# A change to a kernel

A Trainium2 kernel in raw Bass. Each change is traced through the code before it is run; then its result is given, and at the end why.

## The inputs

From the reference program:

~~~python
D_MODEL = 1024
BATCH = 1
SEQ = 256
DEPTH = 1
MIX_WIDTH = D_MODEL
POOL_WIDTH = MIX_WIDTH // 2
POOL_WINDOWS = (2, 4, 8, 16)
N_POOL_GROUPS = len(POOL_WINDOWS)
POOL_GROUP_DIM = POOL_WIDTH // N_POOL_GROUPS
ATTN_WIDTH = MIX_WIDTH - POOL_WIDTH
HEAD_DIM = 64
N_ATTN_HEADS = ATTN_WIDTH // HEAD_DIM
DILATED_BRANCHES = ((128, 1), (512, 4), (2048, 16))
ATTN_BLOCK = 128
IN_WIDTH = POOL_WIDTH + 3 * ATTN_WIDTH
N_REL_BUCKETS = 32
REL_MAX_EXACT = N_REL_BUCKETS // 2
REL_MAX_DISTANCE = 2048
N_EXPERTS = 32
TOP_K = 4
D_EXPERT = D_MODEL
SWIGLU_LIMIT = 7.0
SWIGLU_ALPHA = 1.702
MOE_BLOCK = 128
PLE_DIM = 256
NORM_EPS = 1e-6
NEG_INF = -1e30
DEPTH_2 = 2
EPS = 1e-6
ROPE_THETA = 10000.0
NEG_INF_2 = -1e30
D_FF = 2816
N_BRANCH = 3
MIX_WIDTH_2 = 512
MLA_HEADS = 8
MLA_Q_RANK = 256
MLA_KV_RANK = 128
MLA_NOPE = 64
MLA_ROPE = 32
MLA_V = 64
MLA_QK = MLA_NOPE + MLA_ROPE
ATTN_BLOCK_Q = 128
GDN_HEADS = 4
GDN_DK = 128
GDN_DV = 128
GDN_CONV = 4
GDN_CHUNK = 64
MOBA_HEADS = 8
def setup_inputs(seed=0):
    out = dict(first_inputs(seed))
    for name, value in second_inputs(seed + 1).items():
        if name != "x":
            out[name + "_2"] = value
    return out
def setup_inputs(seed=0):
    import zlib
    import numpy as np
    out = dict(_drawn_inputs(seed))
    spreads = {}
    factors = {'b_gate_up': 8.0,
     'b_down': 8.0,
     'g_ple': 5.631,
     'ffa_norm_2': 4.241,
     'mix_norm_2': 3.331,
     'mla_cq_norm_2': 8.0,
     'mla_ckv_norm_2': 8.0,
     'mla_q_norm_2': 8.0,
     'mla_k_norm_2': 8.0,
     'gdn_out_norm_2': 7.176,
     'moba_q_norm_2': 8.0,
     'moba_k_norm_2': 8.0,
     'ffb_norm_2': 5.158}
    for name, (base, spread) in spreads.items():
        noise = np.random.default_rng([zlib.crc32(name.encode()), seed]).standard_normal(out[name].shape)
        drawn = base * np.exp(spread * noise) if base else spread * noise
        out[name] = jnp.asarray(drawn.astype(out[name].dtype))
    for name, factor in factors.items():
        out[name] = (out[name] * factor).astype(out[name].dtype)
    return out
~~~

## The kernel

This version passes the check below. Parts that the changes do not touch are left out, as marked.

~~~python
import concourse.bass as bass
from concourse import mybir
from concourse.alu_op_type import AluOpType as ALU
from contextlib import ExitStack, contextmanager
from itertools import chain
import numpy as np
F32 = mybir.dt.float32
I32 = mybir.dt.int32
F32R = mybir.dt.float32r
ACT = mybir.ActivationFunctionType
AX = mybir.AxisListType
P = 128
S, D = 256, 1024
NT, KC = S // P, D // P
EPS = 1e-6
NEG = -1e30
H, V = 8, 64
# ... lines 18 to 20 left out
UNIT = 4096
SLOTS, EXTRA_SLOTS = 6, 2
# ... lines 23 to 51 left out
    at, out = 0, {}
# ... lines 53 to 57 left out
CONST = columns([("ident", P), ("ones", P), ("tri", P), ("after_mask", P), ("causal", 2 * P), ("levels", 7 * P), ("cos16", 32),
# ... lines 59 to 63 left out
SILU_TMP, STATS, SCRATCH = 2048, 18804, 19172
# ... lines 65 to 75 left out
        self.count, self.at = list(start), {}
    def add(self, key, bank):
        self.at[key] = (bank, self.count[bank])
        self.count[bank] += 1
class Core:
    def __init__(self, nc, ctx):
# ... lines 82 to 85 left out
        self.const = sb("const", [P, CONST["all"][1]])
        self.fvec = sb("fvec", [P, FVEC["all"][1]])
        self.lvec = sb("lvec", [P, LVEC["all"][1]])
        self.scratch = sb("scratch", [P, SCRATCH])
        self.bank = [ctx.enter_context(nc.psum_tensor(f"bank{b}", [P, 512], F32)) for b in range(8)]
        sem = lambda name: ctx.enter_context(nc.semaphore(name))
        self.arrived = [sem(f"weights_arrived{i}") for i in range(SLOTS + EXTRA_SLOTS)]
# ... lines 93 to 101 left out
        self.ring = [sb(f"ring{i}", [P, UNIT]) for i in range(SLOTS)] + [self.s(at, UNIT) for at in PLE_W]
        self.hT = sb("hT", [P, KC, S])
# ... lines 104 to 109 left out
    def c(self, name, w=None):
        a, b = CONST[name]
        return self.const[:, a:b]
    def f(self, name):
        a, b = FVEC[name]
        return self.fvec[:, a:b]
# ... lines 116 to 118 left out
    def s(self, at, *shape):
        n = int(np.prod(shape))
        v = self.scratch[:, at:at + n]
        if len(shape) == 1:
            return v
        names = "abcd"[:len(shape)]
        return v.rearrange(f"p ({' '.join(names)}) -> p {' '.join(names)}", **dict(zip(names, shape)))
# ... lines 126 to 129 left out
        self.part, self.uses = part, self.parts[part]
# ... lines 131 to 142 left out
    def sem(self, name):
        return self.named("layer" if self.part in range(LAYERS) else self.part, name)
    def at(self, name, n):
        before = self.part * LAYER_COUNT[name] if self.part in range(LAYERS) else 0
        return self.sem(name), n + before if before else n
    def shared(self, name):
        return self.named("shared", name)
    def claim(self, pe, key):
        b, k = self.uses.at[key]
        assert self.claimed[b] == k, key
        self.claimed[b] += 1
        if k:
            pe.wait_ge(self.bank_free[b], k)
        return self.bank[b], self.bank_full[b]
# ... lines 157 to 165 left out
    def filled(self, eng, key):
        b, k = self.uses.at[key]
        eng.wait_ge(self.bank_full[b], k + 1)
        return self.bank[b], self.bank_free[b]
    def evacuated(self, eng, *keys):
        for key in keys:
            b, k = self.uses.at[key]
            eng.wait_ge(self.bank_free[b], k + 1)
def part(bank, *shape):
    n = int(np.prod(shape))
    names = "abc"[:len(shape)]
    return bank[:, 0:n].rearrange(f"p ({' '.join(names)}) -> p {' '.join(names)}", **dict(zip(names, shape)))
# ... lines 178 to 183 left out
def rstd_dve(k, dve, link, v, mean, n):
    link(k.nc.vector.tensor_scalar(v, v, mean, EPS, ALU.mult, ALU.add))
    k.nc.vector.reciprocal(v, v).then_inc(k.sem("inverse_variance"), 1)
    dve.wait_ge(*k.at("rstd_ready", n + 1))
def rstd_act(k, act, v, n):
    act.wait_ge(*k.at("inverse_variance", n + 1))
    k.nc.scalar.activation(v, v, ACT.Sqrt).then_inc(k.sem("rstd_ready"), 1)
def bc(ap, shape):
    return ap.to_broadcast(shape)
def norm_uses(uses, n, banks=(0, 1, 2, 3)):
    for t in range(NT):
        for half in range(2):
            uses.add(("norm", n, t, half), banks[2 * t + half])
def norm_act(k, act, n, x_ready=None, power=0):
    nc, st = k.nc, k.s(STATS, SCRATCH - STATS)
    if x_ready is not None:
        act.wait_ge(*x_ready)
    for t in range(NT):
        nc.scalar.activation(k.h[:, t, :], k.x[:, t, :], ACT.Square, accum_out=st[:, t:t + 1]).then_inc(k.sem("ss_ready"), 1)
    rstd_act(k, act, st[:, 0:2], power)
def norm_dve(k, dve, link, n, gain, power=0):
    nc, st = k.nc, k.s(STATS, SCRATCH - STATS)
    dve.wait_ge(*k.at("ss_ready", 2 * (n + 1)))
    rstd_dve(k, dve, link, st[:, 0:2], 1.0 / D, power)
    for t in range(NT):
        nc.vector.tensor_scalar(k.h[:, t, :], k.x[:, t, :], st[:, t:t + 1], None, ALU.mult).then_inc(k.sem("h_ready"), 1)
    for half in range(2):
        for t in range(NT):
            b, free = k.filled(dve, ("norm", n, t, half))
            nc.vector.tensor_tensor(k.hT[:, 4 * half:4 * half + 4, t * P:(t + 1) * P], part(b, 4, P),
                                    bc(gain[:, 4 * half:4 * half + 4].unsqueeze(2), [P, 4, P]), ALU.mult).then_inc(free, 1)
def norm_pe(k, pe, n):
    nc = k.nc
    for half in range(2):
        for t in range(NT):
            if half == 0:
                pe.wait_ge(*k.at("h_ready", 2 * n + t + 1))
            b, full = k.claim(pe, ("norm", n, t, half))
            for j in range(4):
                c = 4 * half + j
                last = nc.tensor.transpose(b[:, j * P:(j + 1) * P], k.h[:, t, c * P:(c + 1) * P], k.c("ident"))
            last.then_inc(full, 1)
def hT_written(k, eng, n, halves=(0, 1)):
    k.evacuated(eng, *[("norm", n, t, half) for t in range(NT) for half in halves])
# ... lines 228 to 235 left out
    for half in range(2):
# ... lines 237 to 260 left out
                    last = nc.tensor.transpose(b[0:d, j * P:(j + 1) * P], a.qk[:, row, :], k.c("ident"))
# ... lines 262 to 284 left out
                    last = nc.tensor.transpose(b[:, at:at + P], a.prob[t][:, h, c * P:(c + 1) * P], k.c("ident"))
            last.then_inc(full, 1)
    for t in range(NT):
        b, full = k.claim(pe, ("oT", n, t))
# ... lines 289 to 295 left out
def attn_act(k, act, a):
# ... lines 297 to 303 left out
    for t in range(NT):
        for h in range(H):
            act.wait_ge(*k.at("max_ready", 8 * n + 4 * t + h // 2 + 1))
            nc.scalar.activation(a.prob[t][:, h, :], a.prob[t][:, h, :], ACT.Exp, bias=a.st[:, 8 * t + h:8 * t + h + 1],
                                 accum_out=a.st[:, 16 + 8 * t + h:17 + 8 * t + h]).then_inc(k.sem("prob_ready"), 1)
# ... lines 309 to 317 left out
        b, free = k.filled(dve, ("score", n, t, pair))
# ... lines 319 to 339 left out
        b, free = k.filled(dve, ("oT", n, t))
# ... lines 341 to 346 left out
def rows_pe(k, pe, key, w, lhsT, cols, chunks=KC):
    for t in range(NT):
        b, full = k.claim(pe, key + (t,))
        for c in range(chunks):
            last = k.nc.tensor.matmul(b[:, 0:cols], lhsT[:, c, t * P:(t + 1) * P], w[:, c, 0:cols],
                                      start=(c == 0), stop=(c == chunks - 1))
        last.then_inc(full, 1)
    return last
def half_at(k, half):
    return k.part * len(HALVES) + AT[half]
class Splits:
    def __init__(self, k, eng):
        self.k, self.eng, self.done = k, eng, 0
    def to(self, end):
# ... lines 361 to 367 left out
    if half[0] in ("ffn0", "ffn1"):
# ... lines 369 to 389 left out
    layer, at = divmod(i, len(HALVES))
# ... lines 391 to 399 left out
def hi_act(k, act, i):
    if i >= SPLIT_SLOTS:
        act.wait_ge(*half_read(k, i - SPLIT_SLOTS))
    for n, at in pieces(i):
        act.wait_ge(k.later_arrived[n % RAW_SLOTS], 16 * (n // RAW_SLOTS + 1))
        k.nc.scalar.copy(k.w[0][i % SPLIT_SLOTS][:, at], k.raw[n % RAW_SLOTS][:, 0:at.stop - at.start]).then_inc(k.shared("weights_hi"), 1)
def lo_pool(k, pool, i):
    for n, at in pieces(i):
# ... lines 408 to 422 left out
        b, full = k.claim(pe, key)
# ... lines 424 to 435 left out
    for h, half in enumerate(halves):
        w = weights_pe(k, pe, half, 512)
        for t, (b, full) in enumerate(banks):
# ... lines 439 to 448 left out
        for half in range(2):
# ... lines 450 to 452 left out
def lnorm_square(k, act, n, t, half):
    st, at = k.s(STATS, 8), columns_half(half)
    k.nc.scalar.activation(k.h[:, t, at], k.x[:, t, at], ACT.Square, accum_out=st[:, 2 * t + half:2 * t + half + 1])\
        .then_inc(k.sem("ss_ready"), 1)
# ... lines 457 to 460 left out
def lnorm_hi(k, act, n, t, half):
    b, _free = k.filled(act, ("norm", n, t, half))
    k.nc.scalar.copy(k.hT2[0][:, 4 * half:4 * half + 4, t * P:(t + 1) * P], part(b, 4, P)).then_inc(k.sem("hT_hi"), 1)
def lnorm_variance(k, dve, link, n, t):
    V_, st = k.nc.vector, k.s(STATS, 8)
    first, second = st[:, 2 * t:2 * t + 1], st[:, 2 * t + 1:2 * t + 2]
    dve.wait_ge(*k.at("ss_ready", 4 * n + 2 * t + 2))
    link(V_.tensor_scalar(first, first, 1.0 / D, EPS, ALU.mult, ALU.add))
    link(V_.scalar_tensor_tensor(out=first, in0=second, scalar=1.0 / D, in1=first, op0=ALU.mult, op1=ALU.add))
    V_.reciprocal(first, first).then_inc(k.sem("variance_inverse"), 1)
def lnorm_h(k, dve, n, t, half):
    v, at = k.s(STATS, 8)[:, 2 * t:2 * t + 1], columns_half(half)
# ... lines 473 to 478 left out
    b, free = k.filled(dve, ("norm", n, t, half))
# ... lines 480 to 483 left out
    for half in range(2):
        pe.wait_ge(*k.at("h_ready", 4 * n + 2 * t + half + 1))
        b, full = k.claim(pe, ("norm", n, t, half))
        for j in range(4):
            c = 4 * half + j
            last = k.nc.tensor.transpose(b[:, j * P:(j + 1) * P], k.h[:, t, c * P:(c + 1) * P], k.c("ident"))
# ... lines 490 to 517 left out
def lnorm_dve(k, dve, link, n, evacuate, last_first=False):
# ... lines 519 to 538 left out
    for t, half in lo_order(n)[done:]:
# ... lines 540 to 554 left out
        for g, (b, full) in enumerate(banks):
# ... lines 556 to 603 left out
        b, free = k.filled(act, ("gate", n, u))
        k.nc.scalar.activation(silu[:, u % 2, :], b[:, :], ACT.Silu).then_inc(free, 1)
        k.evacuated(act, ("up", n, u))
        at = 2 * u % 12
# ... lines 608 to 615 left out
        b, free = k.filled(dve, ("up", n, u))
# ... lines 617 to 624 left out
    b, free = k.filled(dve, ("ffn_out", n, t, v))
# ... lines 626 to 633 left out
        at = (A_QK, D_QK)[n]
# ... lines 635 to 643 left out
        self.half = (16, 32)[n]
# ... lines 645 to 650 left out
def rope_tables_dve(k, a):
    V_ = k.nc.vector
    for q in range(2):
        gain = k.lv((("q_norm", "k_norm"), ("moba_q", "moba_k"))[a.n][q])
# ... lines 655 to 673 left out
    b, full, _free = k.borrow(dve, ("rope", a.n, 0))
# ... lines 675 to 678 left out
def rope_dve(k, dve, link, a, g):
# ... lines 680 to 684 left out
    rows = a.qk.rearrange("p (r h) d -> p r h d", h=H)[:, r0:r1]
    x1, x2 = rows[:, :, :, a.rope_at:a.rope_at + a.half], rows[:, :, :, a.rope_at + a.half:a.rope_at + 2 * a.half]
    c1, s2, c2, s1 = (bc(table[:, j, r0:r1].unsqueeze(2), [P, r1 - r0, H, a.half]) for j in range(4))
    first = V_.tensor_tensor(tmp[0], x1, s1, ALU.mult)
# ... lines 689 to 693 left out
    last = V_.tensor_tensor(x2, x2, c2, ALU.mult)
# ... lines 695 to 710 left out
def moba_act(k, act, a, i):
    for t in range(NT):
        b, free = k.filled(act, ("moba", i, t))
        to = a.v[:, t] if i == 2 else a.qk[:, (i * NT + t) * H:(i * NT + t + 1) * H, :]
        k.nc.scalar.copy(to, part(b, H, 64)).then_inc(free, 1)
# ... lines 716 to 726 left out
        for half in range(2):
# ... lines 728 to 730 left out
                last = k.nc.tensor.transpose(b[0:a.d, j * P:(j + 1) * P], a.qk[:, row, :], k.c("ident"))
            last.then_inc(full, 1)
def transposed_act(k, act, a):
    act.wait_ge(*k.at("q_scale", 1))
    for q, t in QKT:
        for half in range(2):
            b, free = k.filled(act, ("qkT", a.n, q, t, half))
            to = a.qkT[0:a.d, q, 4 * half:4 * half + 4, t * P:(t + 1) * P]
            if a.n == 0 and q == 0:
                k.nc.scalar.activation(to, part(b, 4, P)[0:a.d], ACT.Identity, scale=k.s(T_SMALL, 1)[0:a.d]).then_inc(free, 1)
            else:
                k.nc.scalar.copy(to, part(b, 4, P)[0:a.d]).then_inc(free, 1)
# ... lines 743 to 760 left out
    b, free = k.filled(dve, ("score", a.n, t, g))
# ... lines 762 to 767 left out
def probs_act(k, act, a, t):
    for h in range(H):
        act.wait_ge(*k.at("max_ready", max_count(a, t, h)))
        m = 8 * t + h
        k.nc.scalar.activation(a.prob[t][:, h, :], a.prob[t][:, h, :], ACT.Exp, bias=a.st[:, m:m + 1],
                               accum_out=a.st[:, 16 + m:17 + m]).then_inc(k.sem("prob_ready"), 1)
# ... lines 774 to 793 left out
        b, full = k.claim(pe, ("pT", a.n, t, g))
# ... lines 795 to 799 left out
                last = k.nc.tensor.transpose(b[:, at:at + P], a.prob[t][:, h, c * P:(c + 1) * P], k.c("ident"))
# ... lines 801 to 804 left out
        b, free = k.filled(act, ("pT", a.n, t, g))
# ... lines 806 to 809 left out
        b, full = k.claim(pe, ("oT", a.n, t))
# ... lines 811 to 819 left out
        b, free = k.filled(dve, ("oT", a.n, t))
# ... lines 821 to 830 left out
        self.P = k.s(A_QK + 2048, NT, GH, P)
# ... lines 832 to 849 left out
        last = nc.tensor.matmul(b[:, h * P:(h + 1) * P], lhsT[:, h, :], rhs[:, h, :], start=True, stop=True)
# ... lines 851 to 858 left out
        last = k.nc.scalar.activation(G.cv[:, c, :], b[:, j * S:(j + 1) * S], ACT.Identity, scale=conv[:, c, 3:4])
# ... lines 860 to 863 left out
    b, free = k.filled(dve, ("raw", i, pair))
# ... lines 865 to 881 left out
def gate_logits_act(k, act):
# ... lines 883 to 886 left out
    nc.scalar.activation(G.beta, G.b_in, ACT.Tanh, scale=0.5)
    act.wait_ge(*k.at("ex_ready", 1))
    nc.scalar.activation(G.ln, G.ex, ACT.Ln, bias=1.0).then_inc(k.sem("softplus"), 1)
def gate_logits_dve(k, dve, link):
# ... lines 891 to 894 left out
    link(V_.scalar_tensor_tensor(out=G.xa, in0=G.xa, scalar=0.0, in1=G.ln, op0=ALU.max, op1=ALU.add))
    V_.tensor_tensor(G.g, G.xa, bc(G.eal.unsqueeze(1), [P, NT, GH]), ALU.mult).then_inc(k.sem("g_ready"), 1)
# ... lines 897 to 900 left out
def heads(ap):
    return bc(ap.unsqueeze(2), [P, GH, P])
def same(k, name):
    return bc(k.c(name).unsqueeze(1), [P, GH, P])
def decay_pe(k, pe):
    G, nc = Gdn(k), k.nc
    b, full = k.claim(pe, ("gc",))
# ... lines 908 to 913 left out
        b, full = k.claim(pe, ("gcB", t))
# ... lines 915 to 917 left out
    b, free = k.filled(dve, ("gc",))
# ... lines 919 to 922 left out
        b, free = k.filled(dve, ("gcB", t))
# ... lines 924 to 935 left out
def lengths_act(k, act):
    G, nc = Gdn(k), k.nc
    act.wait_ge(*k.at("conv_silu", 2))
    for i in range(2):
        nc.scalar.activation(G.sq[:, 4 * i:4 * i + 4, :], G.cv[:, 4 * i:4 * i + 4, :], ACT.Square).then_inc(k.sem("sq_ready"), 1)
def lengths_pe(k, pe):
    G, nc = Gdn(k), k.nc
    b, full = k.claim(pe, ("ss",))
# ... lines 944 to 949 left out
def lengths_dve(k, dve, link):
    G, V_ = Gdn(k), k.nc.vector
    b, free = k.filled(dve, ("ss",))
# ... lines 953 to 957 left out
    for t in range(NT):
        ins = V_.tensor_tensor(G.bdiag[:, t], same(k, "ident"), heads(G.beta2[:, t, :]), ALU.mult)
# ... lines 960 to 969 left out
        b, full = k.claim(pe, (name, t))
# ... lines 971 to 977 left out
        b, full = k.claim(pe, ("betaB", t))
        nc.tensor.matmul(b[:, :], k.c("ones"), G.bdiag[:, t, :, :], start=True, stop=True).then_inc(full, 1)
def turned_pe(k, pe):
    G, nc = Gdn(k), k.nc
    pe.wait_ge(*k.at("conv_silu", 3))
    for key, c0, t in ((("vT", 0), 8, 0), (("vT", 1), 8, 1), (("kdec",), GH, 0)):
        b, full = k.claim(pe, key)
        for h in range(GH):
            last = nc.tensor.transpose(b[:, h * P:(h + 1) * P], G.cv[:, c0 + h, t * P:(t + 1) * P], k.c("ident"))
        last.then_inc(full, 1)
def turned_act(k, act):
    G, nc = Gdn(k), k.nc
    for t in range(NT):
        b, free = k.filled(act, ("vT", t))
        nc.scalar.copy(G.v[:, t], part(b, GH, P)).then_inc(free, 1)
# ... lines 993 to 995 left out
    b, free = k.filled(dve, ("kdec",))
# ... lines 997 to 1001 left out
        b, free = k.filled(dve, ("KK", t))
        V_.tensor_tensor(G.m[:, t], part(b, GH, P), G.decay[:, t], ALU.mult).then_inc(free, 1)
    for t in range(NT):
        b, free = k.filled(dve, ("QK", t))
        V_.tensor_tensor(G.qk[:, t], part(b, GH, P), G.decay[:, t], ALU.mult).then_inc(free, 1)
def lower_dve(k, dve, link):
    G, V_ = Gdn(k), k.nc.vector
    for t in range(NT):
        b, free = k.filled(dve, ("betaB", t))
        k.evacuated(dve, ("KK", t))
        V_.tensor_tensor(G.m[:, t], part(b, GH, P), G.m[:, t], ALU.mult).then_inc(free, 1)
    first = bc(k.c("levels")[:, 0:P].unsqueeze(1), [P, GH, P])
# ... lines 1014 to 1017 left out
    for t in range(NT):
        V_.tensor_tensor(G.XT[:, t], same(k, "ident"), G.XT[:, t], ALU.subtract).then_inc(k.sem("xt_ready"), 1)
def first_level_pe(k, pe):
    G, nc = Gdn(k), k.nc
    for t in range(NT):
        b, full = k.claim(pe, ("X", t))
        pe.wait_ge(*k.at("xt_ready", t + 1))
        for h in range(GH):
            last = nc.tensor.transpose(b[:, h * P:(h + 1) * P], G.XT[:, t, h, :], k.c("ident"))
        last.then_inc(full, 1)
def first_level_act(k, act):
    G = Gdn(k)
    for t in range(NT):
        b, free = k.filled(act, ("X", t))
        k.nc.scalar.copy(G.X[:, t], part(b, GH, P)).then_inc(free, 1)
# ... lines 1033 to 1035 left out
        b, full = k.claim(pe, ("P", lev, t))
# ... lines 1037 to 1045 left out
        b, full = k.claim(pe, ("PX", lev, t))
        heads_mm(nc, b, G.P[:, t], G.XT[:, t]).then_inc(full, 1)
def level_dve(k, dve, lev):
    G, V_ = Gdn(k), k.nc.vector
    mask = bc(k.c("levels")[:, lev * P:(lev + 1) * P].unsqueeze(1), [P, GH, P])
    for t in range(NT):
        b, free = k.filled(dve, ("P", lev, t))
# ... lines 1053 to 1059 left out
        b, free = k.filled(dve, ("PX", lev, t))
# ... lines 1061 to 1066 left out
    b, full = k.claim(pe, ("vn", 0))
# ... lines 1068 to 1072 left out
    b, full = k.claim(pe, ("S1",))
    heads_mm(nc, b, G.kdec, G.vn[:, 0]).then_inc(full, 1)
    b, full = k.claim(pe, ("go", 0))
# ... lines 1076 to 1078 left out
    b, full = k.claim(pe, ("KS",))
    heads_mm(nc, b, G.cv[:, GH:2 * GH, P:2 * P], G.S1).then_inc(full, 1)
    b, full = k.claim(pe, ("QS",))
    heads_mm(nc, b, G.cv[:, 0:GH, P:2 * P], G.S1).then_inc(full, 1)
    fill(2)
    b, full = k.claim(pe, ("vn", 1))
# ... lines 1085 to 1089 left out
    b, full = k.claim(pe, ("go", 1))
# ... lines 1091 to 1102 left out
    b, free = k.filled(dve, ("vn", 0))
    V_.tensor_copy(G.vn[:, 0], part(b, GH, P)).then_inc(free, 1)
    b, free = k.filled(dve, ("S1",))
    V_.tensor_copy(G.S1, part(b, GH, P)).then_inc(free, 1)
    b, free = k.filled(dve, ("go", 0))
    V_.tensor_copy(G.o[:, 0], part(b, GH, P)).then_inc(free, 1)
    b, free = k.filled(dve, ("KS",))
# ... lines 1110 to 1113 left out
    b, free = k.filled(dve, ("QS",))
    dve.wait_ge(*k.at("r_ready", 2))
    V_.tensor_tensor(G.tmp, part(b, GH, P), heads(G.eg[:, 1, :]), ALU.mult).then_inc(free, 1)
    b, free = k.filled(dve, ("vn", 1))
# ... lines 1118 to 1120 left out
    b, free = k.filled(dve, ("go", 1))
    V_.tensor_tensor(G.o[:, 1], part(b, GH, P), G.tmp, ALU.add).then_inc(free, 1)
def z_gain_dve(k, dve):
    k.evacuated(dve, ("z", 0), ("z", 1))
    z8 = k.h[:, 0, :].rearrange("p (a n) -> p a n", n=P)
    k.nc.vector.tensor_tensor(z8, z8, bc(k.lv("out_norm").unsqueeze(1), [P, 8, P]), ALU.mult).then_inc(k.sem("z_ready"), 1)
# ... lines 1127 to 1136 left out
    link(V_.scalar_tensor_tensor(out=st, in0=st, scalar=float(P) ** -0.5, in1=G.rs[:, t, 0:GH], op0=ALU.mult, op1=ALU.mult))
# ... lines 1138 to 1145 left out
def out_turned_pe(k, pe, t):
    G, nc = Gdn(k), k.nc
    b, full = k.claim(pe, ("goT", t))
    pe.wait_ge(*k.at("go_ready", t + 1))
    for h in range(GH):
        last = nc.tensor.transpose(b[:, h * P:(h + 1) * P], G.o[:, t, h, :], k.c("ident"))
    last.then_inc(full, 1)
def out_turned_act(k, act, t):
    b, _free = k.filled(act, ("goT", t))
    k.nc.scalar.copy(k.act2[0][:, 4:8, t * P:(t + 1) * P], part(b, 4, P)).then_inc(k.sem("go_hi"), 1)
def out_turned_dve(k, dve, t):
    b, free = k.filled(dve, ("goT", t))
# ... lines 1158 to 1161 left out
def gates_pe(k, pe, n, q):
    return columns_pe(k, pe, ("gates", n, q), [("gates", n, q)], k.hT2, KC)
def gates_act(k, act, splits, n, q):
    b, free = k.filled(act, ("gates", n, q))
    k.nc.scalar.activation(k.s(GATE_AT[n] + 512 * q, 512), b[:, :], ACT.Tanh, scale=0.5).then_inc(free, 1)
# ... lines 1167 to 1170 left out
def branch_dve(k, dve, link, n, dp):
    V_ = k.nc.vector
    g, comb = k.s(GATE_AT[n] + 512 * dp, 512), k.s(GATE_AT[0] + 512 * dp, 512)
    b, free = k.filled(dve, ("branch", n, dp))
    k.evacuated(dve, ("gates", n, dp))
    to = g if n == 0 else b[:, :]
    gated = V_.scalar_tensor_tensor(out=to, in0=g, scalar=1.0, in1=b[:, :], op0=ALU.add, op1=ALU.mult)
# ... lines 1178 to 1187 left out
def comb_act(k, act, dp):
    act.wait_ge(*k.at("comb_sum", dp + 1))
    b = k.bank[k.uses.at["branch", 1, dp][0]]
    k.nc.scalar.activation(k.hT2[0][:, 2 * dp:2 * dp + 2, :], part(b, 2, S), ACT.Identity, scale=0.5)\
# ... lines 1192 to 1218 left out
    b, free = k.filled(dve, ("wout", t, v))
    x = k.x[:, t, v * 512:(v + 1) * 512]
    k.nc.vector.tensor_tensor(x, b[:, :], x, ALU.add).then_inc(free, 1)
F_MIX, F_POOLED, F_U, F_WPOOL = 0, 2048, 4096, 5120
F_POOLMAT, F_ONEHOT, F_LNC, F_REV, F_RELB = 13136, 15200, 15584, 15968, 16352
DIST = 384
def first_attn(k):
    return Attn(k, 0, FIRST_D, 5968, 12112, 13136, 5968, 9040, [k.s(F_MIX + 4 * S, 4, S)])
# ... lines 1227 to 1233 stand in the diff
    for g in range(4):
        uses.add(("pooled", g), g)
    for g in range(4):
        uses.add(("mixed", g), 4 + g)
    for i in range(4):
        uses.add(("flip", i), i)
    attn_uses(uses, 0)
# ... lines 1241 to 1243 left out
    return uses
def first_part(k, dram, block):
    nc, uses = k.nc, k.parts["first"]
    k.enter("first")
    bias = k.h[:, :, :].rearrange("p t (a n) -> p (t a) n", n=2 * P)
    pooled, mixT = k.s(F_POOLED, 4, S), k.s(F_MIX, KC, S)
    poolmat, u_rows, w_pool = k.s(F_POOLMAT, 4, NT, S), k.s(F_U, NT, 4, P), k.s(F_WPOOL, 4, P)
# ... lines 1251 to 1267 stand in the diff
            sp.dma_start(k.ring[u][:, :], dram["first_units"][u]).then_inc(k.arrived[u], 16)
# ... lines 1269 to 1275 stand in the diff
            sp.dma_start(bias[:, h, :], src).then_inc(k.sem("bias_loaded"), 16)
        for u in range(EXPERT_UNITS):
            if u == 4:
                k.filled(sp, ("oT", 0, 1))
                with k.inside("moe"):
                    moe_biases_sync(k, sp, dram)
                for slot in range(SLOTS, SLOTS + EXTRA_SLOTS):
                    sp.dma_start(k.ring[slot], dram["expert_units"][slot]).then_inc(k.arrived[slot], 16)
            b, n = uses.at[("rows", u, 1) if u < 4 else ("wout", 1, u - 4)]
            sp.wait_ge(k.bank_full[b], n + 1)
# ... lines 1286 to 1300 stand in the diff
            b, full = k.claim(pe, ("pooled", g))
            for t in range(NT):
                last = nc.tensor.matmul(b[:, 0:S], u_rows[:, t, g, :], poolmat[:, g, t, :], start=(t == 0), stop=(t == 1))
            last.then_inc(full, 1)
        for g in range(4):
            b, full = k.claim(pe, ("mixed", g))
            k.evacuated(pe, ("pooled", g))
            nc.tensor.matmul(b[:, 0:S], w_pool[:, g, :], pooled[:, g, :], start=True, stop=True).then_inc(full, 1)
# ... lines 1309 to 1315 left out
        def wout(t, v, chunks):
            if t == 0:
                pe.wait_ge(k.arrived[4 + v], 16)
            w = k.ring[4 + v][:, :].rearrange("p (c n) -> p c n", c=KC)
            b, full = k.claim(pe, ("wout", t, v)) if chunks[0] == 0 else (k.bank[uses.at["wout", t, v][0]], None)
            for c in chunks:
                last = nc.tensor.matmul(b[:, :], mixT[:, c, t * P:(t + 1) * P], w[:, c, :], start=(c == 0), stop=(c == KC - 1))
            if chunks[-1] == KC - 1:
                last.then_inc(k.bank_full[uses.at["wout", t, v][0]], 1)
        every = range(KC)
# ... lines 1326 to 1328 left out
        with k.inside("moe"):
            router_turned_pe(k, pe, 0, 0)
            router_turned_pe(k, pe, 0, 1)
        wout(1, 1, range(4))
        with k.inside("moe"):
            router_turned_pe(k, pe, 1, 0)
            router_pe(k, pe, 0)
# ... lines 1336 to 1359 stand in the diff
        for g in range(4):
            b, free = k.filled(dve, ("mixed", g))
            nc.vector.tensor_scalar(mixT[:, g, :], b[:, 0:S], k.f("pool_scale")[:, g:g + 1], None, ALU.mult).then_inc(free, 1)
        k.evacuated(dve, *[("rows", i, t) for i in range(2) for t in range(NT)])
        nc.vector.memset(k.s(STATS + 4, 1), 0.0).then_inc(k.sem("qk_ready"), 1)
        for i in range(4):
            b, free = k.filled(dve, ("flip", i))
# ... lines 1367 to 1370 left out
SL = 64
ROUNDS = S // SL
M_XSEL, M_ACT, M_ROWS, M_GU, M_SIG, M_Y = 0, 512, 1024, 2048, 3072, 3584
# ... lines 1374 to 1379 left out
def moe_biases_sync(k, sp, dram):
    bgu, b_down = k.s(M_BGU, ROUNDS * E, 16), k.s(M_BDOWN, D)
# ... lines 1382 to 1384 left out
def router_turned_pe(k, pe, t, half):
    b, full = k.claim(pe, ("norm", 0, t, half))
    with k.inside("first"):
        k.evacuated(pe, ("wout", t, half))
    for j in range(4):
        c = 4 * half + j
        last = k.nc.tensor.transpose(b[:, j * P:(j + 1) * P], k.x[:, t, c * P:(c + 1) * P], k.c("ident"))
    last.then_inc(full, 1)
def router_pe(k, pe, t):
    w = k.f("w_router").rearrange("p (c e) -> p c e", c=KC)
    b, full = k.claim(pe, ("logits", t))
    for c in range(KC):
        if c % 4 == 0:
            k.evacuated(pe, ("norm", 0, t, c // 4))
        last = k.nc.tensor.matmul(b[:, 0:E], k.hT[:, c, t * P:(t + 1) * P], w[:, c, :], start=(c == 0), stop=(c == KC - 1))
    last.then_inc(full, 1)
TURN_KEYS = {("rows", 0): 0, ("gu", 0): 2, ("rows", 1): 1, ("gather", 0): 0, ("gu", 1): 3, ("gather", 1): 1, ("selT",): 2, ("y",): 3}
TURN_BEFORE = {("rows", 0): ("gather", 0), ("rows", 1): ("gather", 1), ("gu", 0): ("selT",), ("gu", 1): ("y",),
               ("gather", 0): ("rows", 0), ("gather", 1): ("rows", 1), ("selT",): ("gu", 0), ("y",): ("gu", 1)}
def moe_uses(start):
    uses = BankUses(start)
    for (t, half), bank in zip(((0, 0), (0, 1), (1, 0)), (6, 7, 0)):
        uses.add(("norm", 0, t, half), bank)
    uses.add(("logits", 0), 1)
    uses.add(("norm", 0, 1, 1), 6)
# ... lines 1410 to 1418 left out
def experts_part(k, dram, block):
# ... lines 1420 to 1432 left out
    xsel, acts, rows, gu = k.s(M_XSEL, KC, SL), k.s(M_ACT, KC, SL), k.s(M_ROWS, 2, 512), k.s(M_GU, 2, 4, P)
    sig, y, sel, gsel, gselT = k.s(M_SIG, 2, 4, SL), k.s(M_Y, 512), k.s(M_SEL, NT, P), k.s(M_GSEL, NT, P), k.s(M_GSELT, NT, P)
    rank, gate, bgu = k.s(M_RANK, NT, TURNS), k.s(M_GATE, NT, TURNS), k.s(M_BGU, ROUNDS * E, 16)
    b_down = k.s(M_BDOWN, D)
# ... lines 1437 to 1443 left out
    st = k.s(STATS, 8)
    wide = lambda ap: bc(ap.unsqueeze(2), [P, NT, E])
# ... lines 1446 to 1450 left out
    def _(sp):
        k.enter("moe")
        sp.wait_ge(*k.at("turns_ready", 1))
        last = sp.value_load(last_i[0:1, 0:1], min_val=E // GROUP - 1, max_val=ROUNDS * E // GROUP - 1)
        def load(group, m):
            ahead = SLOTS + EXTRA_SLOTS + m
            turn_filled(sp, (("rows", 0), ("rows", 1), ("y",))[m % EXPERT_UNITS // 2], group * GROUP + m // EXPERT_UNITS)
# ... lines 1458 to 1460 left out
            to = k.ring[slot] if slot >= SLOTS else k.ring[slot][:, :]
            sp.dma_start(to, dram["expert_units"][bass.ds(nxt, 1)].rearrange("o p n -> (o p) n")).then_inc(k.arrived[slot], 16)
# ... lines 1463 to 1475 left out
    def _(pe):
# ... lines 1477 to 1493 left out
        b, full = k.claim(pe, ("count",))
# ... lines 1495 to 1508 left out
        b, full = k.claim(pe, ("gateT",))
        pe.wait_ge(*k.at("gate_ready", 1))
        for t in range(NT):
            last = nc.tensor.transpose(b[0:E, t * P:(t + 1) * P], gate[:, t, 0:E], k.c("ident"))
# ... lines 1513 to 1516 left out
        def product(u, group, turn, b, lhsT, start, stop):
            at = turn * EXPERT_UNITS + u
            slot, before = at % (SLOTS + EXTRA_SLOTS), at // (SLOTS + EXTRA_SLOTS)
            pe.wait_ge(k.arrived[slot], group * (16 * GROUP_UNITS // (SLOTS + EXTRA_SLOTS)) + 16 * (before + (2 if slot < SLOTS else 1)))
            unit = k.ring[slot] if slot >= SLOTS else k.ring[slot][:, :]
# ... lines 1522 to 1527 left out
        def scatter(last=False):
# ... lines 1529 to 1534 left out
        def transposed(half, it):
            b, full = turn_claim(pe, ("gu", half), it)
            turn_evacuated(pe, ("rows", half), it)
            for j in range(4):
                last = nc.tensor.transpose(b[:, j * P:(j + 1) * P], rows[:, half, j * P:(j + 1) * P], k.c("ident"))
            last.then_inc(full, 1)
        with pe.Fori(0, groups_n) as group:
            for turn in range(GROUP):
# ... lines 1543 to 1545 left out
                b, full = turn_claim(pe, ("rows", 0), it)
# ... lines 1547 to 1551 left out
                b, full = turn_claim(pe, ("rows", 1), it)
# ... lines 1553 to 1561 left out
                for t in range(NT):
                    last = nc.tensor.transpose(b[:, t * P:(t + 1) * P], gsel[:, t, :], k.c("ident"))
# ... lines 1564 to 1569 left out
        for half in range(2):
# ... lines 1571 to 1577 left out
        scatter(last=True)
# ... lines 1579 to 1581 left out
    def _(act):
        k.enter("moe")
        nc.scalar.activation(st[:, 6:7], k.c("ones")[:, 0:1], ACT.Sqrt)
        for t in range(NT):
            for half in range(2):
                with k.inside("first"):
                    k.evacuated(act, ("wout", t, half))
                nc.scalar.activation(k.h[:, t, columns_half(half)], k.x[:, t, columns_half(half)], ACT.Square,
                                     accum_out=st[:, 2 * t + half:2 * t + half + 1]).then_inc(k.sem("ss_ready"), 1)
# ... lines 1591 to 1595 left out
        b, free = k.filled(act, ("gateT",))
        nc.scalar.copy(gateT[0:E], part(b, NT, P)[0:E]).then_inc(free, 1)
        turns, groups_n = turns_of(act)
        with act.Fori(0, groups_n) as group:
            for turn in range(GROUP):
                it = group * GROUP + turn
                for half in range(2):
                    b, free = turn_filled(act, ("rows", half), it)
                    nc.scalar.copy(rows[:, half, :], b[:, :]).then_inc(free, 1)
                    act.wait_ge(*k.at("clamped", it * 2 + (half + 1)))
                    nc.scalar.activation(sig[:, half], gu[:, half, :, 0:SL], ACT.Sigmoid, scale=ALPHA)\
                        .then_inc(k.sem("sig_ready"), 1)
                b, free = turn_filled(act, ("selT",), it)
                nc.scalar.copy(gselT, part(b, NT, P)).then_inc(free, 1)
                b, free = turn_filled(act, ("y",), it)
                nc.scalar.copy(y, b[:, :]).then_inc(free, 1)
    @block.vector
    def _(dve):
        V_ = nc.vector
        link = chain_of(dve, k.dve_step, k.linked)
        gain = k.f("g_ffn")
# ... lines 1617 to 1622 left out
        def hT_of(t, half):
            b, free = k.filled(dve, ("norm", 0, t, half))
            V_.tensor_tensor(k.hT[:, 4 * half:4 * half + 4, t * P:(t + 1) * P], part(b, 4, P),
                             bc(gain[:, 4 * half:4 * half + 4].unsqueeze(2), [P, 4, P]), ALU.mult).then_inc(free, 1)
        def h_of(t):
            first, second = st[:, 2 * t:2 * t + 1], st[:, 2 * t + 1:2 * t + 2]
            dve.wait_ge(*k.at("ss_ready", 2 * t + 2))
            link(V_.tensor_scalar(first, first, 1.0 / D, EPS, ALU.mult, ALU.add))
            link(V_.scalar_tensor_tensor(out=first, in0=second, scalar=1.0 / D, in1=first, op0=ALU.mult, op1=ALU.add))
# ... lines 1632 to 1704 left out
        def take(half, b, free):
            V_.tensor_tensor(xsel[:, 4 * half:4 * half + 4, :], part(b, 4, P)[:, :, 0:SL],
                             bc(gain[:, 4 * half:4 * half + 4].unsqueeze(2), [P, 4, SL]), ALU.mult).then_inc(free, 1)
# ... lines 1708 to 1712 left out
        with dve.Fori(0, groups_n) as group:
            for turn in range(GROUP):
# ... lines 1715 to 1720 left out
                for half in range(2):
                    b, free = turn_filled(dve, ("gu", half), it)
                    both = gu[:, half].rearrange("p j (g n) -> p (j g) n", g=2)
                    wide_bias = bias[:, half].rearrange("p j g -> p (j g)").unsqueeze(2)
                    V_.tensor_tensor(both, b[:, :].rearrange("p (a n) -> p a n", n=SL), bc(wide_bias, [P, 8, SL]), ALU.add)\
# ... lines 1726 to 1738 left out
PLE_SG, PLE_HT, PLE_GAINS, PLE_BOTH = 0, 2048, 4096, 6144
# ... lines 1740 to 1750 left out
def ple_weights_sync(k, sp, dram):
    for v in range(2):
        sp.dma_start(k.s(PLE_W[v], UNIT), dram["ple_units"][v]).then_inc(k.sem(f"ple_arrived{v}"), 16)
def ple_proj_sync(k, sp, dram):
    words = PLE_WORDS[2]
    sp.dma_start(k.ring[0][:, 0:words], dram["ple_units"][2, :, 0:words]).then_inc(k.sem("proj_arrived"), 16)
    sp.dma_start(k.ring[0][:, words:words + 2 * S].rearrange("p (c n) -> p c n", c=2), dram["pT"].rearrange("(c p) n -> p c n", p=P))\
        .then_inc(k.sem("p_loaded"), 16)
def ple_small_sync(k, sp, dram):
    with k.inside("moe"):
        k.filled(sp, ("acc", 1, 1))
    sp.dma_start(k.s(PLE_GAINS, D), dram["g_final"]).then_inc(k.sem("g_final_loaded"), 16)
    with k.inside(0):
        sp.dma_start(k.s(PLE_GAINS + D, D), dram["norm_gains"][0]).then_inc(k.sem("gain_loaded"), 16)
# ... lines 1765 to 1783 left out
def ple_gate_pe(k, pe):
    hT = k.s(PLE_HT, KC, S)
# ... lines 1786 to 1798 left out
def ple_sigmoid_act(k, act, t, v):
    rstd = k.s(STATS, 8)[:, 2 * t:2 * t + 1]
    act.wait_ge(*k.at("rstd_ready", t + 1))
    b, free = k.filled(act, ("pgate", v, t))
    k.nc.scalar.activation(k.s(PLE_SG, NT, D)[:, t, columns_half(v)], b[:, :], ACT.Sigmoid, scale=rstd).then_inc(free, 1)
def ple_squares_act(k, act, t, v):
# ... lines 1805 to 1808 left out
    k.nc.scalar.activation(junk, bank[:, :], ACT.Square, accum_out=sum1[:, at:at + 1]).then_inc(k.sem("last_ss"), 1)
    with k.inside(0):
        k.nc.scalar.activation(k.h[:, t, columns_half(v)], k.h[:, t, columns_half(v)], ACT.Square, accum_out=sum2[:, at:at + 1])\
            .then_inc(k.sem("ss_ready"), 1)
# ... lines 1813 to 1816 left out
def ple_act(k, act, splits):
    nc, st = k.nc, k.s(STATS, 8)
    k.enter("ple")
    for t in range(NT):
        for half in range(2):
            with k.inside("moe"):
                k.evacuated(act, ("acc", t, half))
            nc.scalar.activation(k.h[:, t, columns_half(half)], k.x[:, t, columns_half(half)], ACT.Square,
                                 accum_out=st[:, 2 * t + half:2 * t + half + 1]).then_inc(k.sem("ss_ready"), 1)
    for t in range(NT):
        act.wait_ge(*k.at("variance_inverse", t + 1))
        nc.scalar.activation(st[:, 2 * t:2 * t + 1], st[:, 2 * t:2 * t + 1], ACT.Sqrt).then_inc(k.sem("rstd_ready"), 1)
# ... lines 1829 to 1846 left out
def ple_x_dve(k, dve, link, t, v):
    V_, gain = k.nc.vector, k.s(PLE_GAINS, D)[:, columns_half(v)]
# ... lines 1849 to 1852 left out
    V_.tensor_tensor(k.h[:, t, columns_half(v)], b[:, :], gain, ALU.mult).then_inc(k.sem("x_scaled"), 1)
def ple_variance_dve(k, dve, link, t):
    V_ = k.nc.vector
    sum1, sum2, both, first, scale = ple_sums(k)
# ... lines 1857 to 1863 left out
    with k.inside(0):
        dve.wait_ge(*k.at("ss_ready", 2 * t + 2))
# ... lines 1866 to 1883 left out
def ple_dve(k, dve, link):
    V_, st, gain = k.nc.vector, k.s(STATS, 8), k.f("g_ple")
# ... lines 1886 to 1892 left out
    for t in range(NT):
        for half in range(2):
            b, free = k.filled(dve, ("norm", 0, t, half))
            V_.tensor_tensor(k.s(PLE_HT, KC, S)[:, 4 * half:4 * half + 4, t * P:(t + 1) * P], part(b, 4, P),
                             bc(gain[:, 4 * half:4 * half + 4].unsqueeze(2), [P, 4, P]), ALU.mult).then_inc(free, 1)
    for t in range(NT):
        first, second = st[:, 2 * t:2 * t + 1], st[:, 2 * t + 1:2 * t + 2]
        dve.wait_ge(*k.at("ss_ready", 2 * t + 2))
# ... lines 1901 to 1928 left out
    def add(*pairs):
        for key, bank in pairs:
            uses.add(key, bank)
# ... lines 1932 to 1980 left out
def layer_gain(k, sp, dram, layer, n):
    sp.dma_start(k.s(GAIN, D), dram["norm_gains"][layer * 3 + n]).then_inc(k.sem("gain_loaded"), 16)
# ... lines 1983 to 2097 left out
def layer_act(k, act, splits, x_ready):
# ... lines 2099 to 2126 left out
    for t in range(NT):
        for i in range(2):
            b, free = k.filled(act, ("q", t, i))
            nc.scalar.copy(mla.qk[:, t * H + 4 * i:t * H + 4 * i + 4, :], part(b, 4, MLA_D)).then_inc(free, 1)
    splits.past(("up", 0))
    for t in range(NT):
        for i in range(2):
# ... lines 2134 to 2136 left out
            nc.scalar.copy(mla.v[:, t, 4 * i:4 * i + 4, :], part(b, 4, P)[:, :, 64:P]).then_inc(free, 1)
# ... lines 2138 to 2217 left out
def layer_dve(k, dve, link, x_pieces):
# ... lines 2219 to 2249 left out
    for t, (b, free) in enumerate(mla_bank):
        r = (NT + t) * H
        V_.tensor_copy(mla.qk[:, r:r + H, 64:96], bc(b[:, 384:416].unsqueeze(1), [P, H, 32])).then_inc(free, 1)
# ... lines 2253 to 2378 left out
def constants():
# ... lines 2380 to 2394 left out
    const = np.zeros((P, CONST["all"][1]), np.float32)
# ... lines 2396 to 2462 left out
def layout(i):
    const, poolmat, onehot, lnc = constants()
# ... lines 2465 to 2505 left out
~~~

## The check

Each version is built for the chip and then run in the instruction-level simulator with its race detector on. The run must end, and the outputs must be finite and agree with the reference within bounds. A version can fail by a data race, a semaphore race, a deadlock, NaN or inf, wrong values, a read of memory that it has not written, or a refusal by the build. The simulator fills memory that was never written with NaN and refuses most reads of bytes that still belong to an earlier tile.

## Change 1, to the kernel above

~~~diff
--- before.py
+++ after.py
@@ -1227,7 +1227,7 @@
 def first_uses():
     uses = BankUses()
     norm_uses(uses, 0)
-    uses.add(("dist",), 4)
+    uses.add(("dist",), 0)
     for i in range(4):
         for t in range(NT):
             uses.add(("rows", i, t), (4 + 2 * i + t) % 8)
@@ -1251,17 +1251,22 @@
     onehot, lnc, rev = (k.s(a, DIST) for a in (F_ONEHOT, F_LNC, F_REV))
     relb = k.s(F_RELB, H)
     a = first_attn(k)
+    rstd = k.s(STATS, SCRATCH - STATS)[:, 0:2]
     @block.sync
     def _(sp):
-        sp.dma_start(k.x[:, :, :], dram["x"].rearrange("o (t p) d -> p (o t) d", p=P)).then_inc(k.sem("x_loaded"), 16)
-        sp.dma_start(k.const[:, :], dram["const"]).then_inc(k.sem("const_loaded"), 16)
+        x_in = dram["x"].rearrange("o (t p) d -> p (o t) d", p=P)
+        sp.dma_start(k.x[:, 0, :], x_in[:, 0, :]).then_inc(k.sem("x_loaded0"), 16)
+        sp.dma_start(k.const[:, 0:P], dram["const"][:, 0:P]).then_inc(k.sem("ident_loaded"), 16)
         sp.dma_start(k.fvec[:, :], dram["fvec"]).then_inc(k.sem("fvec_loaded"), 16)
+        sp.dma_start(k.x[:, 1, :], x_in[:, 1, :]).then_inc(k.sem("x_loaded1"), 16)
+        sp.dma_start(k.ring[0][:, 0:UNIT // 2], dram["first_units"][0, :, 0:UNIT // 2]).then_inc(k.sem("begin_arrived"), 16)
+        sp.dma_start(k.ring[0][:, UNIT // 2:], dram["first_units"][0, :, UNIT // 2:]).then_inc(k.arrived[0], 16)
         sp.dma_start(k.s(F_ONEHOT, 1, DIST)[0:32], dram["onehot"].unsqueeze(1))\
             .then_inc(k.sem("dist_in"), 16)
         sp.dma_start(lnc[0:H, :], dram["lnc"]).then_inc(k.sem("dist_in"), 16)
         sp.dma_start(relb[0:32, :], dram["rel_bias"]).then_inc(k.sem("dist_in"), 16)
-        for u in range(2):
-            sp.dma_start(k.ring[u][:, :], dram["first_units"][u]).then_inc(k.arrived[u], 16)
+        sp.dma_start(k.ring[1][:, :], dram["first_units"][1]).then_inc(k.arrived[1], 16)
+        sp.dma_start(k.const[:, P:], dram["const"][:, P:]).then_inc(k.sem("const_loaded"), 16)
         sp.dma_start(k.scratch[:, F_POOLMAT:F_POOLMAT + POOL_WORDS], dram["poolmat"]).then_inc(k.sem("pool_in"), 16)
         sp.dma_start(w_pool, dram["w_pool"].rearrange("o g c d -> c (o g) d")).then_inc(k.sem("pool_in"), 16)
         for u in range(2, FIRST_UNITS):
@@ -1269,7 +1274,7 @@
         sp.wait_ge(*k.at("rev_ready", 1))
         sp.dma_start(dram["rev"], rev[0:H, :]).then_inc(k.sem("rev_stored"), 16)
         sp.wait_ge(*k.at("rev_stored", 16))
-        hT_written(k, sp, 0)
+        sp.wait_ge(*k.at("ss_ready", 2))
         base = dram["rev"]
         for h in range(H):
             src = bass.AP(base.tensor, base.offset + h * DIST, [[1, P], [1, 2 * P]])
@@ -1286,15 +1291,34 @@
             sp.dma_start(k.ring[u][:, :], dram["expert_units"][u]).then_inc(k.arrived[u], 16)
     @block.tensor
     def _(pe):
-        pe.wait_ge(*k.at("const_loaded", 16))
-        norm_pe(k, pe, 0)
+        pe.wait_ge(*k.at("ident_loaded", 16))
+        for t in range(NT):
+            pe.wait_ge(*k.at(f"x_loaded{t}", 16))
+            for half in range(2):
+                b, full = k.claim(pe, ("norm", 0, t, half))
+                for j in range(4):
+                    c = 4 * half + j
+                    last = nc.tensor.transpose(b[:, j * P:(j + 1) * P], k.x[:, t, c * P:(c + 1) * P], k.c("ident"))
+                last.then_inc(full, 1)
+        def rows(i, t):
+            w = k.ring[i][:, :].rearrange("p (c n) -> p c n", c=KC)
+            b, full = k.claim(pe, ("rows", i, t))
+            for c in range(KC):
+                if i == 0 and c % 4 == 0:
+                    k.evacuated(pe, ("norm", 0, t, c // 4))
+                if c % 4 == 0 and t == 0 and (i == 0 or c == 0):
+                    pe.wait_ge(*(k.at("begin_arrived", 16) if i + c == 0 else (k.arrived[i], 16)))
+                last = nc.tensor.matmul(b[:, :], k.hT[:, c, t * P:(t + 1) * P], w[:, c, :], start=(c == 0), stop=(c == KC - 1))
+            last.then_inc(full, 1)
+        rows(0, 0)
         b, full = k.claim(pe, ("dist",))
         pe.wait_ge(*k.at("dist_in", 48))
         nc.tensor.matmul(b[0:H, 0:DIST], relb[0:32, :], onehot[0:32, :], start=True, stop=True).then_inc(full, 1)
-        hT_written(k, pe, 0)
-        for i in range(4):
-            pe.wait_ge(k.arrived[i], 16)
-            rows_pe(k, pe, ("rows", i), k.ring[i][:, :].rearrange("p (c n) -> p c n", c=KC), k.hT, 512)
+        rows(0, 1)
+        for i in range(1, 4):
+            for t in range(NT):
+                rows(i, t)
+        pe.wait_ge(*k.at("const_loaded", 16))
         pe.wait_ge(*k.at("pool_in", 32))
         k.evacuated(pe, ("rows", 3, 0), ("rows", 3, 1))
         for g in range(4):
@@ -1336,24 +1360,35 @@
         wout(1, 1, range(4, KC))
     @block.scalar
     def _(act):
-        norm_act(k, act, 0, (k.sem("x_loaded"), 16))
+        for t in range(NT):
+            act.wait_ge(*k.at(f"x_loaded{t}", 16))
+            nc.scalar.activation(k.h[:, t, :], k.x[:, t, :], ACT.Square, accum_out=rstd[:, t:t + 1]).then_inc(k.sem("ss_ready"), 1)
+        rstd_act(k, act, rstd, 0)
+        act.wait_ge(*k.at("rstd_ready", 1))
         for i in range(4):
             for t in range(NT):
                 b, free = k.filled(act, ("rows", i, t))
                 to = (a.qk[:, t * H:(t + 1) * H, :], a.qk[:, (NT + t) * H:(NT + t + 1) * H, :], a.v[:, t, :, :],
                       u_rows[:, t])[i]
-                nc.scalar.copy(to, part(b, *((4, P) if i == 3 else (H, 64)))).then_inc(free, 1)
+                nc.scalar.activation(to, part(b, *((4, P) if i == 3 else (H, 64))), ACT.Identity, scale=rstd[:, t:t + 1]).then_inc(free, 1)
         act.wait_ge(*k.at("rev_stored", 16))
         attn_act(k, act, a)
     @block.vector
     def _(dve):
         link = chain_of(dve, k.dve_step, k.linked)
         dve.wait_ge(*k.at("fvec_loaded", 16))
-        norm_dve(k, dve, link, 0, k.f("g_mix"))
+        gain = k.f("g_mix")
+        for t in range(NT):
+            for half in range(2):
+                b, free = k.filled(dve, ("norm", 0, t, half))
+                nc.vector.tensor_tensor(k.hT[:, 4 * half:4 * half + 4, t * P:(t + 1) * P], part(b, 4, P),
+                                        bc(gain[:, 4 * half:4 * half + 4].unsqueeze(2), [P, 4, P]), ALU.mult).then_inc(free, 1)
+        dve.wait_ge(*k.at("ss_ready", 2))
+        rstd_dve(k, dve, link, rstd, 1.0 / D, 0)
         b, free = k.filled(dve, ("dist",))
         nc.vector.tensor_tensor(rev[0:H, :], b[0:H, 0:DIST], lnc[0:H, :], ALU.add).then_inc(free, 1)
         k.evacuated(dve, ("dist",))
-        nc.vector.tensor_copy(k.s(STATS, 1), k.s(STATS, 1)).then_inc(k.sem("rev_ready"), 1)
+        nc.vector.memset(k.s(STATS + 5, 1), 0.0).then_inc(k.sem("rev_ready"), 1)
         for g in range(4):
             b, free = k.filled(dve, ("pooled", g))
             nc.vector.tensor_copy(pooled[:, g, :], b[:, 0:S]).then_inc(free, 1)
~~~

### Trace

1. The hunks in order.
 - `first_uses`: `("dist",)` moves from bank 4 to bank 0.
 - SP loads: x is split into `x_loaded0`/`x_loaded1`, const into `ident_loaded` (columns 0:P) and `const_loaded` (P:). `ring[0]` is split into `begin_arrived` and `arrived[0]`. `ring[1]` and the rest of const go later.
 - SP bias loads: `hT_written(k, sp, 0)` becomes `ss_ready` ≥ 2.
 - PE: transposes `k.x` instead of `k.h`. A local `rows(i, t)` replaces `rows_pe`, dist goes between rows(0,0) and rows(0,1), and the const wait moves down.
 - ACT: squares per t, a wait on `rstd_ready`, and row evacuation as Identity with `scale=rstd[:, t:t + 1]`.
 - DVE: hT from raw x times gain, then rstd, then dist. The `rev_ready` carrier becomes a memset at STATS+5.

2. Bank numbering. Norm uses banks 0,1,2,3, each at use 0. Dist takes bank 0 use 1. `(4 + 2 * i + t) % 8` gives rows(0,*) banks 4,5 at use 0, rows(1,*) 6,7, rows(2,0) bank 0 use 2, rows(2,1) bank 1 use 1, and rows(3,*) 2,3 at use 1. Pooled 0 is then bank 0 use 3. PE claims norm(0,0), later dist, later rows(2,0): bank 0 order 0,1,2, as `assert self.claimed[b] == k` asks. Bank 4 now begins with rows(0,0) at use 0, then mixed 0. Later parts take their start from counts (`moe_uses(start)`); the caller is left out.

3. Can dist overwrite bank 0 while DVE still reads norm(0,0)? `pe.wait_ge(self.bank_free[b], k)` waits for 1, which only DVE's first hT multiply gives. rows(2,0) waits for 2, given by DVE's add into `rev`. Neither value can be met by another increment, because the next free on bank 0 is ACT's, after rows(2,0) is full.

4. Weight halves. `ring[0]` is viewed as 8 chunks of 512, so UNIT//2 = 2048 covers c = 0..3. In rows(0,0), c=0 has `i + c == 0` and waits for `begin_arrived` 16; c=4 waits for `arrived[0]` 16. rows(0,1) needs no further wait on the same queue. For i=1,2,3 the wait at t=0, c=0 is `arrived[i]` 16. `arrived[0]` still gains 16 for the first load, so the later counts for expert units hold. Each semaphore carries one DMA in this phase, so the full-count rule in the Trainium skill's page "DMA: Bandwidth & Descriptors" (only the full 16 means all data landed) is kept. The expert reload of `ring[0]` waits for rows(0,1) full on bank 5, value 1, which comes after both halves were waited for and read.

5. hT now gets read before all of it is written. rows(0,0) reads `hT[:, c, 0:128]` and waits for norm(0,0,0) at c=0 and norm(0,0,1) at c=4: `bank_free[0]` ≥ 1 and `bank_free[1]` ≥ 1. DVE may be writing columns 128:256 meanwhile; these are disjoint elements. rows(0,1) waits for banks 2 and 3. rows(1..3) follow on PE after all four waits.

6. Identity columns. CONST begins with `("ident", P)` and `at` starts at 0, so 0:P is `ident`. Are other const columns read before P: has landed? The changed PE code uses only `ident` up to rows(3,1), and relb/onehot have `dist_in` 48. PE then waits for `const_loaded` before pooled 0. DVE's next bank after dist is `filled(("pooled", 0))`, and ACT's attention work is fed by PE after that, so both sit behind PE's wait. The hidden attention lines come after it as well.

7. x. PE waits for `x_loaded{t}` before the transposes of that t, ACT before its square. Transposing `k.x` against `ident` straight into a bank already appears in `router_turned_pe`, so the operands are of an accepted kind. The later DVE residual write into `k.x` follows PE through bank fulls and ACT through `ss_ready`.

8. `k.h` and the bias DMA. Formerly PE read `k.h`, hence the hT wait. Now `k.h` is only ACT's Square output. `ss_ready` reaches 2 when both squares are complete, and the SP wait precedes the bias loads. No remaining reader of the old contents is printed.

9. rstd chain. ACT writes columns 0 and 1; DVE waits for `ss_ready` 2, scales, links and takes the reciprocal, giving `inverse_variance` 1. ACT takes the Sqrt and gives `rstd_ready` 1. Does ACT then read its own result too soon as a scale operand? The added `act.wait_ge(*k.at("rstd_ready", 1))` covers it.

10. Can DVE touch STATS+0..1 while ACT still scales rows? The old self-copy of `k.s(STATS, 1)` would have rewritten column 0 in that span. The new memset writes STATS+5, outside 0:2, and `qk_ready` writes STATS+4. The extent of `a.st` is left out, but its DVE writes come after pooled, and PE waits for both rows(3,*) evacuations first, which are ACT's last rstd reads.

11. rev. DVE's add into `rev` frees bank 0 at 2, DVE waits for that through `evacuated`, then the memset raises `rev_ready` 1 and SP stores. `lnc` is covered by PE's `dist_in` wait before the dist matmul whose full DVE awaits.

12. Any cycle? Norm transposes need only loads. DVE's four multiplies need only those and fvec. rstd needs ACT's squares, which need x. Dist needs DVE's first multiply. ACT's rows need rstd, which DVE does before dist. rows(2,0) needs dist evacuated. pooled needs ACT's rows. Every edge points backward.

13. Values. rows put tokens on output partitions (`lhsT` is hT with token columns), so a per-partition rstd for t is the right factor. Gain runs along the channel and stays inside hT. All four row groups, `u_rows` included, get the scale, so the product equals the normalised one up to rounding. Shapes [P,8,64] and [P,4,128] match the destinations; a [P,1] scale with Identity is already used for `conv`.

14. Two new net semaphores come from `k.sem`; its allocation is left out, though names built on the spot such as `ple_arrived{v}` point to creation by name.

15. No fault was found. The riskiest access is rows(0,0) reading hT and half of `ring[0]` early, closed by `k.evacuated(pe, ("norm", 0, t, c // 4))` and the `begin_arrived`/`arrived[0]` waits. Next comes the rstd read, closed by the `rstd_ready` wait and the move to STATS+5. The forecast is a pass.

Verdict before the run: it passes the check (chance of passing: 88 in 100).

### Result

The version passed the check. It also gave the right result on a Trainium2 chip.

## Why change 1 passed

A near version read memory that it had not written, or went out of bounds:

~~~text
RuntimeError: Attempt to read data for sbuf tensor scratch (id: 11) accessed memory that's uninitialized
~~~

From that version to this one:

~~~diff
--- before.py
+++ after.py
@@ -1389,5 +1389,5 @@
         nc.vector.tensor_tensor(rev[0:H, :], b[0:H, 0:DIST], lnc[0:H, :], ALU.add).then_inc(free, 1)
         k.evacuated(dve, ("dist",))
-        nc.vector.tensor_copy(k.s(STATS + 5, 1), k.s(STATS + 4, 1)).then_inc(k.sem("rev_ready"), 1)
+        nc.vector.memset(k.s(STATS + 5, 1), 0.0).then_inc(k.sem("rev_ready"), 1)
         for g in range(4):
             b, free = k.filled(dve, ("pooled", g))
~~~

The change could most easily have broken at the instruction that carries `rev_ready`. In the old kernel it was `nc.vector.tensor_copy(k.s(STATS, 1), k.s(STATS, 1))`, a self-copy of a word that ACT's `accum_out` had already filled. In the new order that word holds the rstd that ACT reads as `scale=rstd[:, t:t + 1]`, so the carrier has to use another word.

The near version used `tensor_copy(k.s(STATS + 5, 1), k.s(STATS + 4, 1))`. The only printed write of STATS+4 in this part is `nc.vector.memset(k.s(STATS + 4, 1), 0.0)` for `qk_ready`, which stands later on DVE, after the pooled and mixed work. The copy therefore read a scratch word never written, and the message says so: "sbuf tensor scratch (id: 11) accessed memory that's uninitialized". It does not name the instruction, but the two versions differ in that one line alone.

The present line, `nc.vector.memset(k.s(STATS + 5, 1), 0.0)`, has no input, and its output lies outside the two rstd words. The deciding rule is the check's own: a version can fail by a read of memory that it has not written.

The early reads of `hT` and `ring[0]` are closed by `k.evacuated(pe, ("norm", 0, t, c // 4))` and the waits on `begin_arrived` and `arrived[0]`.

The trace in hindsight. The forecast was right. Step 10 decides it: it places the memset at STATS+5, outside 0:2. It asks only about overwriting rstd, and does not say that a memset, unlike a copy, reads nothing; that is the point the near version failed on.

Step 14's count of two net semaphores holds on the printed lines. `x_loaded0`, `x_loaded1`, `ident_loaded` and `begin_arrived` are four new names, and this part drops `x_loaded` and, with the calls of `norm_dve` and `norm_pe`, `h_ready`.

Step 4's "Each semaphore carries one DMA in this phase" holds for the weight semaphores it discusses, not for all: `dist_in` carries three DMAs and `pool_in` two, and their waits of 48 and 32 ask for the full sums.

Steps 6 (the hidden attention lines), 10 (the extent of `a.st`) and 14 (allocation of names) rested on left-out lines. The pass settles for the simulator that the names build and that no race was found there; the chip run gave the right result.

To carry over. When an instruction that exists only to carry a semaphore increment is moved to a new scratch word, check both that its output misses live data and that every word it reads was written earlier; a memset has no input to check.
